# A change to a kernel

A Trainium2 kernel in Tile for eight cores. Each change is traced through the code before it is run; then its result is given, and at the end why.

## The inputs

From the reference program:

~~~python
D_MODEL = 1024
BATCH = 1
SEQ = 256
DEPTH = 2
GRID_W = 64
CTX_LEN = 256
D_MIX = D_MODEL
N_HEADS_MLA = 8
QK_NOPE_DIM = 64
QK_ROPE_DIM = 32
QK_HEAD_DIM = QK_NOPE_DIM + QK_ROPE_DIM
V_HEAD_DIM = 64
Q_LORA_RANK = 384
KV_LORA_RANK = 256
D_ATTN = N_HEADS_MLA * V_HEAD_DIM
D_CONV = D_MIX // 4
CONV_WIDTH = 31
D_POOL = D_MIX // 4
POOL_WINDOWS = (2, 4, 8, 16)
POOL_GROUP_DIM = D_POOL // len(POOL_WINDOWS)
ROPE_THETA = 10000.0
Q_BLOCK = 128
OFF_Q = 0
OFF_KV = OFF_Q + Q_LORA_RANK
OFF_KR = OFF_KV + KV_LORA_RANK
OFF_CONV = OFF_KR + QK_ROPE_DIM
OFF_POOL = OFF_CONV + 2 * D_CONV
D_IN = OFF_POOL + D_POOL
N_GROUPS = 4
EXPERTS_PER_GROUP = 8
N_EXPERTS = N_GROUPS * EXPERTS_PER_GROUP
TOP_K_IN_GROUP = 2
D_EXPERT = D_MODEL // 4
LN_EPS = 1e-5
RMS_EPS = 1e-6
DEEPNORM_ALPHA = (2 * DEPTH) ** 0.25
DEEPNORM_BETA = (8 * DEPTH) ** -0.25
kernel_name = "hymba_mla_conformer_pool_hmoe_diffusion_trunk"
~~~

The reference program's inputs, by name, type and shape, before any split over the cores:

~~~text
x: bfloat16 [1, 256, 1024]
c: bfloat16 [1, 1024]
ctx: bfloat16 [1, 256, 1024]
c_ctx: bfloat16 [1024]
w_ada: bfloat16 [2, 1024, 6144]
b_ada: bfloat16 [2, 6144]
w_in: bfloat16 [2, 1024, 1440]
g_q: bfloat16 [2, 384]
w_uq: bfloat16 [2, 384, 768]
g_kv: bfloat16 [2, 256]
w_ukv: bfloat16 [2, 256, 1024]
conv_w: bfloat16 [2, 31, 256]
conv_b: bfloat16 [2, 256]
conv_ln_g: bfloat16 [2, 256]
conv_ln_b: bfloat16 [2, 256]
pool_w: bfloat16 [2, 4, 64, 64]
pool_scale: bfloat16 [2, 256]
w_out: bfloat16 [2, 1024, 1024]
ln1_g: bfloat16 [2, 1024]
ln1_b: bfloat16 [2, 1024]
w_router_group: bfloat16 [2, 1024, 4]
b_router_group: bfloat16 [2, 4]
w_router_expert: bfloat16 [2, 1024, 32]
b_router_expert: bfloat16 [2, 32]
w_gate: bfloat16 [2, 32, 1024, 256]
w_up: bfloat16 [2, 32, 1024, 256]
w_down: bfloat16 [2, 32, 256, 1024]
ln2_g: bfloat16 [2, 1024]
ln2_b: bfloat16 [2, 1024]
~~~

## The kernel

This version passes the check below. Parts that the changes do not touch are left out, as marked.

~~~python
import numpy as np
import ml_dtypes
from concourse import mybir, bass
F32 = mybir.dt.float32
BF = mybir.dt.bfloat16
ACT = mybir.ActivationFunctionType
ALU = mybir.AluOpType
AX = mybir.AxisListType
RG = [list(range(8))]
ALPHA = float(4 ** 0.25)
SCALE = float(1.0 / np.sqrt(96.0))
WINDOWS = (2, 4, 8, 16)
# ... lines 13 to 15 left out
def _consts():
# ... lines 17 to 25 left out
    for r in range(8):
# ... lines 27 to 30 left out
        for g, w in enumerate(WINDOWS):
            lo = np.clip(pos - w // 2, 0, 255)
            hi = np.clip(pos + w // 2 - 1, 0, 255)
            cnt = (hi - lo + 1)
            inv[64 * (g % 2):64 * (g % 2) + 64, g // 2, :] = np.tile(1.0 / cnt, 2)[None, :]
            t = np.arange(256)
            M = ((t[:, None] >= lo[None]) & (t[:, None] <= hi[None])).astype(np.float32)
            M[pos, np.arange(32)] -= cnt
            for ty in range(2):
                A[ty, :, g, :, ty, :] = M.reshape(8, 32, 32).transpose(1, 0, 2)
# ... lines 41 to 64 left out
def kernel(tc, ins, outs):
# ... lines 66 to 72 left out
    V, S, G, T = nc.vector, nc.scalar, nc.gpsimd, nc.tensor
# ... lines 74 to 76 left out
    with ExitStack() as st:
        sb = st.enter_context(tc.sbuf_pool(name="sb", bufs=1))
# ... lines 79 to 82 left out
        wk = st.enter_context(tc.sbuf_pool(name="wk", bufs=1))
        wk2 = st.enter_context(tc.sbuf_pool(name="wk2", bufs=2))
        def bank(dt=F32):
            return pp.tile([128, 512], F32, tag="bank", name="bank") if dt == F32 else pp.tile([128, 1024], BF, tag="bank", name="bankb")
# ... lines 87 to 91 left out
        def exchange_all(jobs):
            with tc.collective(replica_groups=RG, shared_outs=[j[0] for j in jobs], sems=len(jobs)) as cc:
                sems = cc.sems
                incs = [cc.remote_dma_broadcast_einops(d, s_, remote_sem=sm, **pat) for (d, s_, pat), sm in zip(jobs, sems)]
                for (d, _, _), sm, inc in zip(jobs, sems, incs):
                    cc.wait_inc(sm, inc, acquire=[d])
        gate = [None]
        def load(out, in_):
            i = nc.sync.dma_start(out=out, in_=in_)
            if gate[0] is not None:
                tc.add_manual_dep(i.ins, gate[0].ins.name, SYNC, reason="gate")
# ... lines 103 to 108 left out
        identb = cb[:, 0:128]
# ... lines 110 to 112 left out
        def load_ada(l, part):
            n, off = (256, 0) if part == 0 else (512, 2048)
            if part and l == 0:
                ws = [wdp.tile([128, 4, n], BF, name="wada10", tag="wdn") for _ in range(2)]
            else:
                t = sb.tile([128, 8, n], BF, name=f"wada{part}{l}", tag="PY" if part else ("Pb" if l else "PT"))
                ws = [t[:, 0:4, :], t[:, 4:8, :]]
            src = ins["w_ada"][l, :, bass.ds(pid * n + off, n)].rearrange("(h k p) n -> h p k n", p=128, h=2)
            for h in range(2):
                load(ws[h][:], src[h]) if part and l == 0 else load(ws[h], src[h])
            w = [ws[k // 4][:, k % 4, :] for k in range(8)]
            b = sb.tile([1, n], BF, name=f"bada{part}{l}", tag=f"bada{part}")
            load(b[:], ins["b_ada"][l:l + 1, bass.ds(pid * n + off, n)])
            return w, b
# ... lines 127 to 133 left out
        adaw = {}
        adaw[0, 0] = load_ada(0, 0)
        xh = sb.tile([128, 512], BF, name="xh", tag="xh")
        for h in range(2):
            for ty, nm in enumerate(("x", "ctx")):
                load(xh[64 * h + 32 * ty:64 * h + 32 * ty + 32, :],
                     ins[nm][0, bass.ds(pid * 32, 32), 512 * h:512 * h + 512])
# ... lines 141 to 145 left out
        psc = bank(BF)
        T.transpose(psc[:, 0:16], crow[:], identb[0:16, 0:16])
# ... lines 148 to 150 left out
        S.activation(th[:], cT[:], ACT.Tanh, scale=0.5)
        sl = sb.tile([128, 16], F32, name="sl")
        V.scalar_tensor_tensor(sl[:], th[:], 1.0, cT[:], op0=ALU.add, op1=ALU.mult)
# ... lines 154 to 157 left out
        V.tensor_tensor(sT[:, :, 2:4], slv, sT[:, :, 0:2], op=ALU.subtract)
# ... lines 159 to 164 left out
        def ada_mm(l, part):
            w, b = adaw[l, part]
            n = 256 if part == 0 else 512
            hi = sb.tile([8, n], BF, name=f"ahi{part}", tag=f"ahi{part}")
            src = sb.tile([8, n], BF, name=f"asrc{part}", tag=f"asrc{part}")
            ps = bank()
# ... lines 171 to 173 left out
            S.activation(hi[:], ps[0:8, 0:n], ACT.Copy)
            return l, part, n, hi, src, ps
        def ada_job(mm, after=None):
            l, part, n, hi, src, ps = mm
            i = asrc_done[0] = V.scalar_tensor_tensor(src[:], hi[:], negm[:], ps[0:8, 0:n], op0=ALU.mult, op1=ALU.add)
# ... lines 179 to 186 left out
        def mod1_feat(l):
            ps = bank()
# ... lines 189 to 192 left out
            pv = ps[:, 0:32].rearrange("p (j v r t) -> p v r j t", j=2, v=2, r=4)
            mv = m[:].rearrange("p v (r j t) -> p v r j t", r=4, j=2)
            V.tensor_copy(mv[:, 0], pv[:, 0])
            V.tensor_scalar(mv[:, 1], pv[:, 1], 1.0, None, op0=ALU.add)
            return m
        def mod_bc(l):
            res = []
            for j in range(4):
                ps = bank()
                for h in range(2):
                    T.matmul(ps[64 * h:64 * h + 64, :], lhsT=selT[:, 2 * j + h, :], rhs=adaB[l][:],
                             start=True, stop=True)
                t = sb.tile([128, 512], F32, name=f"modbc{j}")
                S.activation(t[:], ps[:], ACT.Identity, bias=(1.0 if j == 2 else 0.0))
                res.append(t)
            return res
        def load_win(l):
# ... lines 210 to 213 left out
            if l == 0:
                ada_part(0, 0)
                gate[0] = asrc_done[0]
# ... lines 217 to 221 left out
        L[0]["w_in"] = load_win(0)[0]
        cf = sb.tile([128, 320], F32, name="cf")
        load(cf[:], cfd[bass.ds(pid, 1), :, :].rearrange("o p n -> (o p) n"))
        pairf = cf[:, 0:128]
        invc = cf[:, 128:256].rearrange("p (c t) -> p c t", c=2)
        cosT = cf[:, 256:288]
        sinT = cf[:, 288:320]
        identf_t = sb.tile([128, 128], F32, name="identf")
        V.tensor_copy(identf_t[:], identb)
        identf = identf_t[:]
        def load_small(l):
            d = L[l]
            def bc(nm, lo, np_, n, tile_):
                load(tile_[lo:lo + np_, 0:n], ins[nm][l:l + 1, 0:n].broadcast_to([np_, n]))
            gkv = sb.tile([128, 256], BF, name="gkv")
            bc("g_kv", 64, 64, 256, gkv)
            gq = sb.tile([64, 384], BF, name="gq")
            bc("g_q", 0, 64, 384, gq)
            w_uq = sb.tile([128, 3, 768], BF, name="w_uq")
            load(w_uq[:], ins["w_uq"][l].rearrange("(k p) n -> p k n", p=128))
# ... lines 242 to 244 left out
            for i, nm in enumerate(("conv_b", "conv_ln_g", "conv_ln_b")):
                load(cvp[:, i, :], ins[nm][l:l + 1, :].broadcast_to([64, 256]))
            pw = sb.tile([128, 2, 128], BF, name="pw")
            G.memset(pw[:], 0.0)
# ... lines 249 to 251 left out
            d.update(w_uq=w_uq, w_ukv=w_ukv, gq=gq, gkv=gkv, cvp=cvp, pw=pw)
# ... lines 253 to 259 left out
        def load_layer_b(l):
            d = L[l]
            lnp = sb.tile([128, 4, 512], BF, name="lnp")
            for i, nm in enumerate(("ln1_g", "ln1_b", "ln2_g", "ln2_b")):
                for h in range(2):
                    load(lnp[64 * h:64 * h + 64, i, :],
                         ins[nm][l:l + 1, 512 * h:512 * h + 512].broadcast_to([64, 512]))
# ... lines 267 to 273 left out
            G.tensor_copy(wr[:], wrb[:])
            rb = sb.tile([1, 36], F32, name="rb")
            G.tensor_copy(rb[:], rbb[:])
# ... lines 277 to 289 left out
        G.memset(ones64[:], 1.0)
        ones64 = ones64[:]
        mhalf = sb.tile([128, 1], F32, name="mhalf")
        G.memset(mhalf[:], -0.5)
        epsc = sb.tile([128, 3], F32, name="epsc")
        G.memset(epsc[:], 0.0)
        G.memset(epsc[:, 1:2], 1e-5)
        def rstd_of(var, p0, p1, scale, eps, nm):
            v = wk.tile([128, 1], F32, name=nm + "v")
            V.tensor_scalar(v[p0:p1], var, float(scale), float(eps), op0=ALU.mult, op1=ALU.add)
            r = wk.tile([128, 1], F32, name=nm + "r")
            G.tensor_tensor(r[p0:p1], v[p0:p1], mhalf[p0:p1], op=ALU.pow)
            return r
        warmsrc = sb.tile([128, 512], BF, name="warmsrc")
        for i in range(4):
            V.tensor_copy(warmsrc[:, 128 * i:128 * i + 128], identb)
        def warm(n, after=None):
            ps = bank()
            for i in range(n):
                m = T.matmul(ps[:], lhsT=identb, rhs=warmsrc[:], start=True, stop=True)
                if after is not None:
                    tc.add_manual_dep(m.ins, after.ins.name, SYNC, reason="warm")
        def prep_q(l):
# ... lines 313 to 318 left out
            psw = bank(BF)
            for pr in range(4):
                for c in range(2):
                    src = wkc[:, c, 128 * pr:128 * pr + 128]
                    T.transpose(psw[:, pr * 256 + c * 128:pr * 256 + c * 128 + 128], src, identb)
            wv = wukT[:].rearrange("p a b -> p (a b)")
            S.activation(wv[:, 0:512], psw[:, 0:512], ACT.Copy)
            V.tensor_copy(wv[:, 512:1024], psw[:, 512:1024])
            d["wukT"] = wukT
        def prep_conv(l):
            d = L[l]
            psd = bank(BF)
            for c in range(2):
                T.transpose(psd[:, c * 32:c * 32 + 32], d["cw"][0:32, c * 128:c * 128 + 128], identb[0:32, 0:32])
            cwT = sb.tile([128, 2, 32], F32, name="cwT")
            V.tensor_scalar(cwT[:, :, 0:31], psd[:, 0:64].rearrange("p (c n) -> p c n", c=2)[:, :, 0:31], 0.5, None, op0=ALU.mult)
            V.tensor_copy(cwT[:, :, 31:32], psd[:, 0:64].rearrange("p (c n) -> p c n", c=2)[:, :, 31:32])
            d["cwT"] = cwT
            d["diag"] = sb.tile([128, 2, 31, 128], BF, name="diag", tag="dg")
            d["taps"] = [(c, t) for c in range(2) for t in range(31)]
        def build_taps(l, eng, n, after=None):
            d = L[l]
            taps, d["taps"] = d["taps"][:n], d["taps"][n:]
            for c, t in taps:
                o, w = d["diag"][:, c, t, :], d["cwT"][:, c, t:t + 1]
                if eng == "S":
                    i = S.activation(o, identb, ACT.Copy, scale=w)
                else:
                    i = (V if eng == "V" else G).tensor_scalar(o, identb, w, None, op0=ALU.mult)
                if after is not None:
                    follow(after, i)
        def follow(*chain):
# ... lines 351 to 364 stand in the diff
        G.memset(UTg[:, 9, :], 0.0)
        ktsrc = sb.tile([128, 5, 64], BF, name="ktsrc")
        G.memset(ktsrc[:, 4, :], 0.0)
        def split_ps(hi, lo, ps):
            S.activation(hi, ps, ACT.Copy)
            return V.tensor_tensor(lo, ps, hi, op=ALU.subtract)
        def norm_stats(xin, psy, gate, nm, warms, mid=None):
            y = wk.tile([128, 512], F32, name="pn_y", tag="pn")
            i0 = V.tensor_tensor(y[:], psy[:], gate[:], op=ALU.mult)
            z = y
            if warms:
                warm(warms[0], i0)
            V.scalar_tensor_tensor(z[:], xin[:], ALPHA, y[:], op0=ALU.mult, op1=ALU.add)
            stt = wk.tile([128, 6], F32, name="pn_st")
            V.bn_stats(stt[:], z[:])
            mv = wk.tile([128, 3], F32, name="pn_mv")
            V.bn_aggr(mv[:, 0:2], stt[:])
            V.scalar_tensor_tensor(mv[:, 1:2], mv[:, 0:1], mv[:, 0:1], mv[:, 1:2], op0=ALU.mult, op1=ALU.add)
            V.tensor_scalar(mv[:, 2:3], mv[:, 0:1], -1.0, None, op0=ALU.mult)
            ps = bank()
            T.matmul(ps[:, 0:3], lhsT=pairf, rhs=epsc[:], start=True, stop=False)
            T.matmul(ps[:, 0:3], lhsT=pairf, rhs=mv[:], start=False, stop=True)
            if mid is not None:
                mid()
            mm = wk.tile([128, 3], F32, name="pn_mm", tag="mm" + nm)
            i1 = V.tensor_copy(mm[:], ps[:, 0:3])
            v = wk.tile([128, 1], F32, name="pn_v")
            v_ins = V.scalar_tensor_tensor(v[:], mm[:, 0:1], mm[:, 2:3], mm[:, 1:2], op0=ALU.mult, op1=ALU.add)
            r = wk.tile([128, 1], F32, name="pn_r", tag="r" + nm)
            G.tensor_tensor(r[:], v[:], mhalf[:], op=ALU.pow)
            if warms:
                warm(warms[1], i1)
            return z, mm, r, v_ins
        def norm_apply(zmr, lng, lnb, o, t=None, late=None, want_ins=False):
            z, mm, r, v_ins = zmr
            t = z if t is None else t
            i = V.scalar_tensor_tensor(t[:], z[:], mm[:, 0:1], lng, op0=ALU.subtract, op1=ALU.mult)
            tc.add_manual_dep(i.ins, (late or v_ins).ins.name, NOSYNC, reason="late")
            i = V.scalar_tensor_tensor(o[:], t[:], r[:], lnb, op0=ALU.mult, op1=ALU.add)
# ... lines 404 to 409 stand in the diff
            m1 = mod1[l]
            extra = sb.tile([128, 512], BF, name="extra")
            G.memset(extra[:], 0.0)
            psx = bank()
# ... lines 414 to 430 stand in the diff
                hT_lo = V.tensor_tensor(hT[:, k, 1, :], hfv[:, k], hT[:, k, 0, :], op=ALU.subtract)
# ... lines 432 to 437 stand in the diff
            for k in range(8):
                for hl in range(2):
                    s0 = dict(start=(k == 0 and hl == 0), stop=(k == 7 and hl == 1))
                    T.matmul(psA[64:128, 0:288], lhsT=hT[:, k, hl, :], rhs=w[:, k, 384:672], **s0)
# ... lines 442 to 453 stand in the diff
                r = wk.tile([128, nh, 32], F32, name=nm + "r")[p0:p0 + 64]
                sv = src3.rearrange("p n (a h i) -> p n a h i", a=2, h=2)
                rv = r.rearrange("p n (a h i) -> p n a h i", a=2, h=2)
                s5 = sinT[p0:p0 + 64].rearrange("p (a h i) -> p a h i", a=2, h=2)
                for h in range(2):
                    for a in range(2):
                        V.tensor_tensor(rv[:, :, a, h, :], sv[:, :, a, 1 - h, :],
                                        s5[:, a, h, :].unsqueeze(1).broadcast_to([64, nh, 8]), op=ALU.mult)
                rope_i[0] = V.tensor_tensor(o, o, r, op=ALU.add)
                return o
            rope_i = [None]
            kr = rope(psA[64:128, 256:288].unsqueeze(1), 1, "kr", 64)
            kr_i = rope_i[0]
            kr3 = wk.tile([128, 96], BF, name="kr3")
# ... lines 468 to 479 stand in the diff
            ktv = ktsrc[:, 0:4, :].rearrange("p (c h) t -> p c h t", c=2)
            split_ps(ktv[:, :, 0, :], ktv[:, :, 1, :], psk[:, 0:128].rearrange("p (c t) -> p c t", c=2))
# ... lines 482 to 494 stand in the diff
            psn = bank()
            for pr in range(4):
                for k in range(3):
                    for hl in range(2):
                        for b in range(2):
                            q_mm = T.matmul(psn[64 * b:64 * b + 64, 64 * pr:64 * pr + 64],
                                     lhsT=wq[:, k, 96 * (2 * pr + b):96 * (2 * pr + b) + 64], rhs=qnT[:, k, hl, :],
                                     start=(k == 0 and hl == 0), stop=(k == 2 and hl == 1))
            qnp = sb.tile([128, 2, 4, 64], BF, name="qnp")
            qnp_lo = split_ps(qnp[:, 0], qnp[:, 1], psn[:, 0:256].rearrange("p (a t) -> p a t", a=4))
            psr2 = bank()
            for k in range(3):
                for hl in range(2):
                    rr = wq[:, k, :].rearrange("p (h n) -> p h n", h=8)[:, :, 64:96]
                    T.matmul(psr2[0:64, 0:256], lhsT=qnT[:, k, hl, :], rhs=rr,
                             start=(k == 0 and hl == 0), stop=(k == 2 and hl == 1))
# ... lines 511 to 513 left out
            for b in range(2):
                ps = bank()
                for c in range(2):
                    for pr in range(4):
                        for hl in range(2):
                            o = (c * 4 + pr) * 64
                            qa_mm = T.matmul(ps[:, o:o + 64], lhsT=d["wukT"][64 * b:64 * b + 64, pr, 128 * c:128 * c + 128],
                                     rhs=qnp[64 * b:64 * b + 64, hl, pr, :], start=(hl == 0), stop=(hl == 1))
                pvs.append(ps[:].rearrange("p (c r t q) -> p c t r q", c=2, r=4, t=2))
            def qa_split(ty):
                for b in range(2):
                    split_ps(qa[b][:, 0, :, ty], qa[b][:, 1, :, ty], pvs[b][:, :, ty])
            qa_split(0)
            for k in range(8):
# ... lines 528 to 535 stand in the diff
            u2 = wk.tile([128, 256], F32, name="u2")
            u2_i = V.scalar_tensor_tensor(u2[64:128], tg[64:128], 1.0, psB[64:128, 0:256], op0=ALU.add, op1=ALU.mult)
            vsrc = sb.tile([128, 512], BF, name="vsrc")
            S.activation(vsrc[64:128, 0:256], cn[64:128], ACT.Copy)
            V.tensor_tensor(vsrc[64:128, 256:512], cn[64:128], vsrc[64:128, 0:256], op=ALU.subtract)
            pisrc = sb.tile([64, 512], BF, name="pisrc")
            split_ps(pisrc[:, 0:256], pisrc[:, 256:512], psB[0:64, 0:256])
            PIg = sb.tile([64, 8, 512], BF, name="PIg", tag="PY")
            follow(qnp_lo, u2_i)
            packs = [(0, 0), (0, 1)] if last else [(0, 0), (0, 1), (1, 0), (1, 1)]
            npk = len(packs)
            scores = {}
            def score_k(ty, b):
                n = 512 if ty == 0 else 256
                ps = scores[ty, b] = bank()
                i = 0
                for c in range(2):
                    for (qh, kh) in ((0, 0), (1, 0), (0, 1)):
                        rhs = KTg[:, :, c * 2 + kh, :] if ty == 0 else KTg[:, :, c * 2 + kh, 32:64]
                        T.matmul(ps[:, 0:n], lhsT=qa[b][:, qh, c, ty].rearrange("p r q -> p (r q)"), rhs=rhs,
                                 start=(i == 0), stop=False)
                        i += 1
            score_k(0, 0)
            psu = bank()
            for c in range(2):
                T.transpose(psu[:, 64 * c:64 * c + 64], u2[64:128, 128 * c:128 * c + 128], identf[64:128, 64:128])
            utsrc = sb.tile([128, 2, 2, 64], BF, name="utsrc")
            split_ps(utsrc[:, :, 0, :], utsrc[:, :, 1, :], psu[:, 0:128].rearrange("p (c t) -> p c t", c=2))
            qr = rope(psr2[0:64, 0:256].rearrange("p (n i) -> p n i", n=8), 8, "qr", 0)
            pst = bank()
            for h in range(8):
                T.transpose(pst[0:32, 64 * h:64 * h + 64], qr[:, h, :], identf[0:64, 0:64])
            exchange_all([
                (UTg[:, 1:9, :], utsrc[:].rearrange("p a b t -> p (a b t)"), dict(repeat="R p f -> S p R f")),
                (Vg[0:64], vsrc[64:128, :], dict(repeat="R p f -> S p R f")),
                (PIg[:], pisrc[:], dict(repeat="R p f -> S p R f"))])
            nc.sync.dma_start(out=Vg[64:128].rearrange("p (i b) f -> p i b f", b=2)[:, :, 0, :],
                              in_=Vg[0:64].rearrange("p (i b) f -> p i b f", b=2)[:, :, 1, :])
            score_k(0, 1)
            qrs = sb.tile([96, 2, 2, 4, 32], BF, name="qrs")
            def qr_split(ty):
                pv = pst[0:32, :].rearrange("p (r b t q) -> p t b r q", r=4, b=2, t=2)[:, ty]
                S.activation(qrs[0:32, ty], pv, ACT.Copy)
                S.activation(qrs[64:96, ty], pv, ACT.Copy)
                return V.tensor_tensor(qrs[32:64, ty], pv, qrs[0:32, ty], op=ALU.subtract)
            qr_split(0)
            if not last:
# ... lines 583 to 589 stand in the diff
                L[0]["poolA"] = L[1]["poolA"] = poolA
            mixT = sb.tile([128, 8, 2, 64], BF, name="mixT")
# ... lines 592 to 623 stand in the diff
                    for hl in range(2):
                        T.matmul(psc[64 * hl:64 * hl + 64, 128 * c:128 * c + 128],
                                 lhsT=uw[:, 2 * c + hl, t:t + 32, :].rearrange("p q t -> p (q t)"),
                                 rhs=d["diag"][:, c, t, :], start=(t == 0), stop=(t == 30))
            if not last:
                exchange_all([ada_job(ada_mm(0, 1), e1_last)])
            gate[0] = e1_last
            load_wout(l, 0, 4)
            load_layer_b(l)
            gate[0] = None
            PT = sb.tile([128, 4, 4, 128], BF, name="PT", tag="PT")
            for i in range(4):
                psp = bank(BF)
                for pk in range(npk):
                    T.transpose(psp[:, 128 * pk:128 * pk + 128], Pb[:, pk, 128 * i:128 * i + 128], identb)
                dst = PT[:, i, 0:npk, :].rearrange("p a b -> p (a b)")
                if i % 2:
                    follow(e1_last, V.tensor_copy(dst, psp[:, 0:128 * npk]))
                else:
                    S.activation(dst, psp[:, 0:128 * npk], ACT.Copy)
            psm = bank()
            for g in range(4):
                i = 0
                for s in range(8):
                    for hl in range(2):
                        a = 64 * (g % 2)
                        T.matmul(psm[a:a + 64, 64 * (g // 2):64 * (g // 2) + 64],
                                 lhsT=PIg[:, s, hl * 256 + g * 64:hl * 256 + g * 64 + 64], rhs=d["poolA"][:, g, s, :],
                                 start=(i == 0), stop=(i == 15))
                        i += 1
            gate[0] = e1_last
            if not last:
                load_cw(1)
                adaw[1, 1] = load_ada(1, 1)
                adaw[1, 0] = load_ada(1, 0)
            experts = load_experts(l, 0, 2)
            gate[0] = None
# ... lines 661 to 663 left out
            S.activation(pmh[:, 0], pm[:], ACT.Copy)
            V.tensor_tensor(pmh[:, 1], pm[:], pmh[:, 0], op=ALU.subtract)
            cl = wk.tile([64, 256], F32, name="cl")
            conv_last = V.tensor_tensor(cl[:], psc[64:128, 0:256], d["cvp"][:, 0, :], op=ALU.add)
            V.tensor_tensor(cl[:], psc[0:64, 0:256], cl[:], op=ALU.add)
            cst = wk.tile([64, 6], F32, name="cst")
            V.bn_stats(cst[:], cl[:])
            cmv = wk.tile([64, 2], F32, name="cmv")
            V.bn_aggr(cmv[:], cst[:])
            rc = rstd_of(cmv[:, 1:2], 0, 64, 1.0, 1e-5, "rc")
            V.scalar_tensor_tensor(cl[:], cl[:], cmv[:, 0:1], d["cvp"][:, 1, :], op0=ALU.subtract, op1=ALU.mult)
            V.scalar_tensor_tensor(cl[:], cl[:], rc[0:64], d["cvp"][:, 2, :], op0=ALU.mult, op1=ALU.add)
# ... lines 676 to 688 stand in the diff
                for i in range(4):
                    for hl in range(2):
                        T.matmul(ps[:, 0:128 * npk], lhsT=Vg[:, 2 * i, hl * 256 + c * 128:hl * 256 + c * 128 + 128],
                                 rhs=PT[:, i, 0:npk, :].rearrange("p a b -> p (a b)"),
                                 start=(i == 0 and hl == 0), stop=(i == 3 and hl == 1))
                t = sb.tile([128, 2, 4, 4, 32], BF, name=f"oT{c}", tag=f"oT{c}")
                split_ps(t[:, 0, 0:npk].rearrange("p a b q -> p (a b q)"),
                         t[:, 1, 0:npk].rearrange("p a b q -> p (a b q)"), ps[:, 0:128 * npk])
                oT.append(t)
                if c == 0:
                    psl = bank()
                    for c2 in range(2):
                        for hl in range(2):
                            T.matmul(psl[:, 64 * c2:64 * c2 + 64], lhsT=d["pw"][:, c2, :], rhs=pmh[:, hl, c2, :],
                                     start=(hl == 0), stop=(hl == 1))
                    pl = wk.tile([128, 2, 64], F32, name="pl")
                    for c2 in range(2):
# ... lines 706 to 728 stand in the diff
                    i = 0
                    for c in range(2):
                        for hl in range(2):
                            h = 2 * pr + b
                            rhs = oT[c][:, hl].rearrange("p (t b) r q -> p t b r q", t=2)[:, 0:nt, b, pr, :]
                            T.matmul(pso[64 * b:64 * b + 64, 64 * pr:64 * pr + 32 * nt],
                                     lhsT=d["w_ukv"][:, c, 128 * h + 64:128 * h + 128], rhs=rhs,
                                     start=(i == 0), stop=(i == 3))
                            i += 1
# ... lines 738 to 743 stand in the diff
            else:
                adas.append(ada_mm(1, 1))
                zmr = norm_stats(xf, psw, mod[0], "pn1", (2, 1), lambda: adas.append(ada_mm(1, 0)))
            h2 = wk.tile([128, 512], F32, name="h2", tag="hf")
            h2_last = norm_apply(zmr, mod[2][:], mod[1][:], h2, h2, want_ins=True)
            psh = bank()
            phv = psh[:].rearrange("p (h j t) -> p h j t", h=2, j=4)
            for j in range(4):
                T.transpose(phv[:, :, j, :], h2[:, 128 * j:128 * j + 128], identf)
            h2T = [sb.tile([128, 4, 64], F32, name="h2Ta", tag="hT"), wk.tile([128, 4, 64], F32, name="h2Tb", tag="u2")]
            S.activation(h2T[0][:].rearrange("p k t -> p (k t)"), psh[:, 0:256], ACT.Copy)
            V.tensor_copy(h2T[1][:].rearrange("p k t -> p (k t)"), psh[:, 256:512])
            hb = sb.tile([128, 512], BF, name="hb", tag="xh")
            G.tensor_copy(hb[:], h2[:])
            psg = bank()
# ... lines 759 to 771 left out
            V.tensor_tensor(em[:], lg[:, 4:36].rearrange("p (g e) -> p g e", g=4),
                            goh[:].unsqueeze(2).broadcast_to([128, 4, 8]), op=ALU.add)
# ... lines 774 to 777 left out
            if last:
# ... lines 779 to 781 left out
            psr = bank()
# ... lines 783 to 788 left out
            def make_sel(j):
                rk = rkm
                if j:
                    rk = wk.tile([128, 32], F32, name="rkj")
                    V.tensor_scalar(rk[:], rkm[:], -16.0 * j, None, op0=ALU.add)
                Sel = sb.tile([128, 2, 8, 2, 16], BF, name="Sel")
                for g in range(2):
                    V.tensor_tensor(Sel[:, g], rk[:].rearrange("p (r e) -> p r e", r=8)[:, :, 2 * g:2 * g + 2].unsqueeze(3).broadcast_to([128, 8, 2, 16]),
                                    iotab.unsqueeze(1).unsqueeze(1).broadcast_to([128, 8, 2, 16]), op=ALU.is_equal)
                return Sel
            def dispatch(Sel, warm_it=False, more=()):
                srcs = sb.tile([128, 2, 8, 8, 32], BF, name="srcs", tag="VH")
                Hcs = sb.tile([128, 2, 8, 8, 32], BF, name="Hcs", tag="KD")
                Hc, jobs = [], []
                for g in range(2):
                    srcg = srcs[:, g]
                    for jj in range(2):
                        b2 = [bank(), bank()]
# ... lines 807 to 811 left out
                        for h in range(2):
# ... lines 813 to 817 left out
                            else:
                                S.activation(o, i, ACT.Copy)
# ... lines 820 to 823 left out
                if warm_it:
                    warm(9)
                exchange_all(list(more) + jobs)
                return Hc
            def combine_weights():
# ... lines 829 to 831 left out
                S.activation(gex[:], lg[:, 0:4], ACT.Exp, bias=gm[:, 1:2], accum_out=gs[:, 0:1])
# ... lines 833 to 835 left out
                S.activation(t2[:], t8[:, 0:2], ACT.Exp, bias=nv1[:], accum_out=gs[:, 1:2])
# ... lines 837 to 840 left out
                V.reciprocal(dn[:], dn[:])
# ... lines 842 to 846 left out
            def sel_weighted(Sel, cmbb, nm="SelWT"):
                SelW = sb.tile([64, 4, 8, 16], BF, name="SelW")
                for g in range(2):
                    V.tensor_tensor(SelW[:, 2 * g:2 * g + 2].rearrange("p e r s -> p r e s"), Sel[0:64, g],
                                    cmbb[0:64, :].rearrange("p (r e) -> p r e", r=8)[:, :, 2 * g:2 * g + 2].unsqueeze(3).broadcast_to([64, 8, 2, 16]),
                                    op=ALU.mult)
                psT = bank(BF)
                for e in range(4):
                    T.transpose(psT[:, 64 * e:64 * e + 64], SelW[:, e].rearrange("p r s -> p (r s)"), identb[0:64, 0:64])
                SelWT = sb.tile([128, 4, 64], BF, name=nm)
                S.activation(SelWT[:].rearrange("p e t -> p (e t)"), psT[:, 0:256], ACT.Copy)
# ... lines 858 to 861 left out
            def run_experts(experts, Hc, again=False, mid=None):
                Yd, jobs = [], []
                ys = sb.tile([128, 2, 2, 1024], BF, name="ys", tag="PY")
                if again:
                    ydt = sb.tile([128, 2, 2, 1024], BF, name="ydf", tag="VH")
                    yds = [ydt[:, 0], ydt[:, 1]]
                else:
                    yds = [sb.tile([128, 2, 1024], BF, name=f"yds{g}", tag=["PT", "Pb"][g])[:] for g in range(2)]
                hids = {}
                def up(e):
                    g, ee = e // 2, e % 2
                    wgt, wup, wdn = experts[e]
                    ps = bank()
# ... lines 875 to 881 left out
                    S.activation(t[:], ps[:, 0:256], ACT.Tanh, scale=0.5)
                    i = V.scalar_tensor_tensor(t[:], t[:], 1.0, ps[:, 0:256], op0=ALU.add, op1=ALU.mult)
# ... lines 884 to 888 left out
                def down(e):
                    y, ee = ys[:, e // 2], e % 2
                    for h in range(2):
                        ps = bank()
# ... lines 893 to 897 left out
                        else:
                            S.activation(y[:, ee, 512 * h:512 * h + 512], ps[:], ACT.Copy)
# ... lines 900 to 916 left out
            def gather(SelWT, Yd, more=None):
                ps = bank()
                if more is not None:
                    T.matmul(ps[:], lhsT=identb, rhs=more[:], start=True, stop=False)
# ... lines 921 to 928 left out
            call = sb.tile([1, 8, 2], F32, name="call")
            Hc = dispatch(Sel, True, [(call[:], cmx[:], dict(repeat="R p f -> S p R f"))] + ada_jobs)
            vmx = wk.tile([1, 1], F32, name="vmx")
            V.reduce_max(vmx[:], call[:].rearrange("p a b -> p (a b)"), axis=AX.X)
            vmi = wk.tile([1, 1], mybir.dt.int32, name="vmi")
            V.tensor_copy(vmi[:], vmx[:])
            cmbb = combine_weights()
# ... lines 936 to 942 stand in the diff
            def mid():
                mid_res.append(sel_weighted(Sel, cmbb))
                if not last:
                    mod1[1] = mod1_feat(1)
                mid_res.append(nc.values_load(vmi[0:1, 0:1], min_val=0, max_val=64))
            Yd = run_experts(experts, Hc, mid=mid)
            warm(7)
            SelWT, most = mid_res
            if not last:
                gate[0] = first_mul[0]
                L[1]["w_in"], rest = load_win(1)
                gate[0] = None
            with tc.If(most > 16):
                for j in range(1, 4):
                    Sel = make_sel(j)
                    Hcf = dispatch(Sel)
                    SelWTf = sel_weighted(Sel, cmbb, "SelWTf")
                    Ydf = run_experts(load_experts(l), Hcf, True)
                    V.tensor_tensor(extra[:], extra[:], gather(SelWTf, Ydf)[:], op=ALU.add)
            psy = gather(SelWT, Yd, extra)
            if not last:
                gate[0] = ys_last[0]
# ... lines 965 to 973 stand in the diff
        G.memset(latmask[:], 0.0)
        G.memset(latmask[0:32], 1.0)
        G.memset(latmask[64:96], 1.0)
        latmask = latmask[:]
        x2 = layer(0, xf)
        fin = layer(1, x2)
        fgs = [sb.tile([32, 8, 512], BF, name=f"fg{h}", tag=["VH", "PY"][h]) for h in range(2)]
# ... lines 981 to 983 left out
~~~

## The check

Each version is built for the chip and then run in the instruction-level simulator with its race detector on. The run must end, and the outputs must be finite and agree with the reference within bounds. A version can fail by a data race, a semaphore race, a deadlock, NaN or inf, wrong values, a read of memory that it has not written, or a refusal by the build. The simulator fills memory that was never written with NaN and refuses most reads of bytes that still belong to an earlier tile. Tile gives a tile its slot at its first write; tiles of one tag take their slots in the order in which the code first writes them, while other ready work may be reordered; a deadlock over slots is found when the kernel is built.

## Change 1, to the kernel above

~~~diff
--- before.py
+++ after.py
@@ -351,14 +351,13 @@
             for a, b in zip(chain, chain[1:]):
                 tc.add_manual_dep(b.ins, a.ins.name, NOSYNC, reason="order")
         load_small(0)
-        adaw[0, 1] = load_ada(0, 1)
         gate[0] = None
         xf = sb.tile([128, 512], F32, name="xf0", tag="xx")
         S.activation(xf[:], xh[:], ACT.Copy)
         prep_conv(0)
-        for eng, n in (("V", 10), ("S", 5), ("V", 11), ("S", 5), ("V", 11), ("S", 5), ("V", 10), ("S", 5)):
-            build_taps(0, eng, n)
-        warm(14)
+        build_taps(0, "V", 10)
+        build_taps(0, "S", 6)
+        warm(6)
         mod1 = [mod1_feat(0), None]
         UTg = sb.tile([128, 10, 256], BF, name="UTg")
         G.memset(UTg[:, 0, :], 0.0)
@@ -404,6 +403,7 @@
             return i if want_ins else o
         Pbs = [sb.tile([128, 4, 512], BF, name="Pb0", tag="Pb"), None]
         G.memset(Pbs[0][:, 2:4, :], 0.0)
+        mod_next = [None]
         def layer(l, xf):
             d = L[l]
             last = l == 1
@@ -414,17 +414,19 @@
             pxv = psx[:].rearrange("p (h j t) -> p h j t", h=2, j=4)
             for j in range(4):
                 x_tr = T.transpose(pxv[:, :, j, :], xf[:, 128 * j:128 * j + 128], identf)
-            if last:
-                warm(4, x_tr)
+            warm(4, x_tr)
             hT = sb.tile([128, 8, 2, 64], BF, name="hT", tag="hT")
             hf = wk.tile([128, 512], F32, name="hf", tag="hf")
             px3 = psx[:].rearrange("p (a q) -> p a q", q=32)
             hf3 = hf[:].rearrange("p (a q) -> p a q", q=32)
             hfv = hf[:].rearrange("p (k t) -> p k t", k=8)
+            hf_i = None
             for q in range(2):
                 a, k = slice(8 * q, 8 * q + 8), slice(4 * q, 4 * q + 4)
-                V.tensor_tensor(hf3[:, a], px3[:, a], m1[:, 1, a].unsqueeze(2).broadcast_to([128, 8, 32]), op=ALU.mult)
-                V.tensor_tensor(hf3[:, a], hf3[:, a], m1[:, 0, a].unsqueeze(2).broadcast_to([128, 8, 32]), op=ALU.add)
+                i = V.tensor_tensor(hf3[:, a], px3[:, a], m1[:, 1, a].unsqueeze(2).broadcast_to([128, 8, 32]), op=ALU.mult)
+                if q:
+                    follow(hf_i, i)
+                hf_i = V.tensor_tensor(hf3[:, a], hf3[:, a], m1[:, 0, a].unsqueeze(2).broadcast_to([128, 8, 32]), op=ALU.add)
                 S.activation(hT[:, k, 0, :], hfv[:, k], ACT.Copy)
             for q in range(2):
                 k = slice(4 * q, 4 * q + 4)
@@ -432,6 +434,10 @@
             if last:
                 build_taps(1, "V", 8, hT_lo)
                 build_taps(1, "S", 8)
+            else:
+                build_taps(0, "V", 20, hT_lo)
+                build_taps(0, "S", 12)
+                build_taps(0, "G", 14)
             w = d["w_in"]
             psA = bank()
             psB = pp1.tile([128, 512], F32, tag="long", name="psB")
@@ -442,12 +448,12 @@
                     T.matmul(psA[0:64, 0:384], lhsT=hT[:, k, hl, :], rhs=w[:, k, 0:384], **s0)
             ckv = psA[64:128, 0:256]
             junk = wk.tile([128, 384], F32, name="junk")
+            ssq = wk.tile([128, 1], F32, name="ssq")
+            S.activation(junk[0:64, 0:384], psA[0:64, 0:384], ACT.Square, accum_out=ssq[0:64])
+            rq = rstd_of(ssq[0:64], 0, 64, 1.0 / 384, 1e-6, "rq")
             ssk = wk.tile([128, 1], F32, name="ssk")
             S.activation(junk[64:128, 0:256], ckv, ACT.Square, accum_out=ssk[64:128])
             rk = rstd_of(ssk[64:128], 64, 128, 1.0 / 256, 1e-6, "rk")
-            ssq = wk.tile([128, 1], F32, name="ssq")
-            S.activation(junk[0:64, 0:384], psA[0:64, 0:384], ACT.Square, accum_out=ssq[0:64])
-            rq = rstd_of(ssq[0:64], 0, 64, 1.0 / 384, 1e-6, "rq")
             def rope(src3, nh, nm, p0):
                 o = wk.tile([128, nh, 32], F32, name=nm + "o")[p0:p0 + 64]
                 V.tensor_tensor(o, src3, cosT[p0:p0 + 64].unsqueeze(1).broadcast_to([64, nh, 32]), op=ALU.mult)
@@ -468,12 +474,22 @@
             kr3_0 = V.tensor_copy(kr3[64:128, 0:32], kr[:, 0, :])
             V.tensor_copy(kr3[64:128, 32:64], kr[:, 0, :])
             kr3_i = V.tensor_tensor(kr3[64:128, 64:96], kr[:, 0, :], kr3[64:128, 0:32], op=ALU.subtract)
+            qn = wk.tile([64, 384], F32, name="qn")
+            qn_i = V.scalar_tensor_tensor(qn[:], psA[0:64, 0:384], rq[0:64], d["gq"][:], op0=ALU.mult, op1=ALU.mult)
             cn = wk.tile([128, 256], F32, name="cn")
             cn_i = V.scalar_tensor_tensor(cn[64:128], ckv, rk[64:128], d["gkv"][64:128, :], op0=ALU.mult, op1=ALU.mult)
-            qn = wk.tile([64, 384], F32, name="qn")
-            qn_i = V.scalar_tensor_tensor(qn[:], psA[0:64, 0:384], rq[0:64], d["gq"][:], op0=ALU.mult, op1=ALU.mult)
-            follow(cn_i, kr_i)
-            follow(kr3_i, qn_i)
+            follow(qn_i, cn_i, kr3_0)
+            KTg = sb.tile([128, 8, 5, 64], BF, name="KTg", tag="KD")
+            Vg = sb.tile([128, 8, 512], BF, name="Vg", tag="VH")
+            psq = bank()
+            for c in range(3):
+                q_tr = T.transpose(psq[:, 64 * c:64 * c + 64], qn[:, 128 * c:128 * c + 128], identf[0:64, 0:64])
+            if not last:
+                gate[0] = q_tr
+                adaw[0, 1] = load_ada(0, 1)
+                gate[0] = None
+            qnT = sb.tile([128, 3, 2, 64], BF, name="qnT")
+            qnT_lo = split_ps(qnT[:, :, 0, :], qnT[:, :, 1, :], psq[:, 0:192].rearrange("p (c t) -> p c t", c=3))
             psk = bank()
             for c in range(2):
                 T.transpose(psk[:, 64 * c:64 * c + 64], cn[64:128, 128 * c:128 * c + 128], identf[64:128, 64:128])
@@ -482,13 +498,6 @@
             psr = bank(BF)
             T.transpose(psr[0:96, 0:64], kr3[64:128, :], identb[64:128, 64:128])
             S.activation(ktsrc[0:96, 4, :], psr[0:96, 0:64], ACT.Copy)
-            KTg = sb.tile([128, 8, 5, 64], BF, name="KTg", tag="KD")
-            Vg = sb.tile([128, 8, 512], BF, name="Vg", tag="VH")
-            psq = bank()
-            for c in range(3):
-                q_tr = T.transpose(psq[:, 64 * c:64 * c + 64], qn[:, 128 * c:128 * c + 128], identf[0:64, 0:64])
-            qnT = sb.tile([128, 3, 2, 64], BF, name="qnT")
-            qnT_lo = split_ps(qnT[:, :, 0, :], qnT[:, :, 1, :], psq[:, 0:192].rearrange("p (c t) -> p c t", c=3))
             exchange_all([(KTg[:], ktsrc[:], dict(repeat="R p a f -> S p R a f"))])
             prep_q(l)
             wq = d["w_uq"]
@@ -528,8 +537,8 @@
                 for hl in range(2):
                     s0 = dict(start=(k == 0 and hl == 0), stop=(k == 7 and hl == 1))
                     i = T.matmul(psB[64:128, :], lhsT=hT[:, k, hl, :], rhs=w[:, k, 672:1184], **s0)
-                    if k >= 4:
-                        follow(qa_mm if k >= 6 else q_mm, i)
+                    if k >= 4 + 2 * (not last):
+                        follow(q_mm if k == 4 + 2 * (not last) else qa_mm, i)
                     T.matmul(psB[0:64, 0:256], lhsT=hT[:, k, hl, :], rhs=w[:, k, 1184:1440], **s0)
             tg = wk.tile([128, 256], F32, name="tg")
             S.activation(tg[64:128], psB[64:128, 256:512], ACT.Tanh, scale=0.5)
@@ -583,7 +592,7 @@
                 qa_split(1)
                 qr_i = qr_split(1)
             if last:
-                mod = mod_bc(l)
+                mod = mod_next[0]
             if not last:
                 poolA = sb.tile([64, 4, 8, 64], BF, name="poolA")
                 load(poolA[:], cad[bass.ds(pid, 1), :, :].rearrange("o p (g s t) -> (o p) g s t", g=4, s=8))
@@ -592,32 +601,46 @@
             if last:
                 G.memset(mixT[:, 0:4, :, 32:64], 0.0)
             Pb = Pbs[0] if not last else sb.tile([128, 4, 512], BF, name="Pb1", tag="Pb")
-            for (ty, b) in packs:
-                pk = ty * 2 + b
+            sm = {}
+            def softmax_a(ty, b):
                 n = 512 if ty == 0 else 256
-                if ty:
-                    score_k(ty, b)
                 ps = scores[ty, b]
                 rhs = KTg[0:96, :, 4, :] if ty == 0 else KTg[0:96, :, 4, 32:64]
                 T.matmul(ps[:, 0:n], lhsT=qrs[:, ty, b].rearrange("p r q -> p (r q)"), rhs=rhs, start=False, stop=True)
                 mx = wk2.tile([128, 1], F32, name="mx")
                 V.reduce_max(mx[:], ps[:, 0:n], axis=AX.X)
                 nm = wk2.tile([128, 1], F32, name="nmx")
-                V.tensor_scalar(nm[:], mx[:], -SCALE, None, op0=ALU.mult)
+                i = V.tensor_scalar(nm[:], mx[:], -SCALE, None, op0=ALU.mult)
                 den = wk2.tile([128, 1], F32, name="den")
                 pe = wk2.tile([128, 512], BF, name="pexp")
                 S.activation(pe[:, 0:n], ps[:, 0:n], ACT.Exp, scale=SCALE, bias=nm[:], accum_out=den[:])
+                sm[ty, b] = den, pe
+                return i
+            def softmax_b(ty, b):
+                den, pe = sm[ty, b]
                 rden = wk2.tile([128, 1], F32, name="rden")
-                V.reciprocal(rden[:], den[:])
+                i = V.reciprocal(rden[:], den[:])
                 if ty == 0:
-                    V.tensor_scalar(Pb[:, pk, :], pe[:], rden[:], None, op0=ALU.mult)
+                    V.tensor_scalar(Pb[:, b, :], pe[:], rden[:], None, op0=ALU.mult)
                 else:
-                    pb_i = V.tensor_scalar(Pb[:, pk, :].rearrange("p (s t) -> p s t", s=8)[:, :, 32:64],
+                    V.tensor_scalar(Pb[:, 2 + b, :].rearrange("p (s t) -> p s t", s=8)[:, :, 32:64],
                                     pe[:, 0:256].rearrange("p (s t) -> p s t", s=8), rden[:], None, op0=ALU.mult)
+                return i
+            softmax_a(0, 0)
+            nm_i = softmax_a(0, 1)
             uw = sb.tile([128, 4, 62, 2], BF, name="uw")
             for (off, a, b_, lo) in ((0, 17, 32, 0), (1, 0, 32, 15), (2, 0, 15, 47)):
                 src = UTg[:, bass.ds(pid + off, 1), :].rearrange("p o (a t q) -> p (o a) q t", q=32, t=2)
                 e1_last = V.tensor_copy(uw[:, :, lo:lo + b_ - a, :], src[:, :, a:b_, :])
+                follow(nm_i, e1_last)
+            follow(e1_last, softmax_b(0, 0))
+            softmax_b(0, 1)
+            if not last:
+                for b in range(2):
+                    score_k(1, b)
+                    softmax_a(1, b)
+                for b in range(2):
+                    softmax_b(1, b)
             psc = pp1.tile([128, 512], F32, tag="long", name="psc")
             for c in range(2):
                 for t in range(31):
@@ -676,13 +699,20 @@
             ct = wk.tile([64, 256], F32, name="ct")
             S.activation(ct[:], cl[:], ACT.Tanh, scale=0.5)
             V.scalar_tensor_tensor(ct[:], ct[:], 1.0, cl[:], op0=ALU.add, op1=ALU.mult)
-            V.tensor_scalar(ct[:], ct[:], 0.5, None, op0=ALU.mult)
             if not last:
                 mod = mod_bc(l)
             lnb2 = wk.tile([128, 512], F32, name="lnb2", tag="pn")
             G.tensor_tensor(lnb2[:], d["lnp"][:, 1, :], mod[2][:], op=ALU.mult)
             G.tensor_tensor(mod[1][:], mod[1][:], lnb2[:], op=ALU.add)
             G.tensor_tensor(mod[2][:], mod[2][:], d["lnp"][:, 0, :], op=ALU.mult)
+            def conv_out():
+                pscT = bank()
+                for c2 in range(2):
+                    T.transpose(pscT[:, 64 * c2:64 * c2 + 64], ct[:, 128 * c2:128 * c2 + 128], identf[0:64, 0:64])
+                hi, lo = [mixT[:, 4:6, h, :].rearrange("p c (t q) -> p c t q", t=2) for h in range(2)]
+                pv = pscT[:, 0:128].rearrange("p (c q t) -> p c t q", c=2, t=2)
+                S.activation(hi, pv, ACT.Copy, scale=0.5)
+                V.scalar_tensor_tensor(lo, pv, 0.5, hi, op0=ALU.mult, op1=ALU.subtract)
             oT = []
             for c in range(2):
                 ps = bank()
@@ -706,23 +736,24 @@
                         V.tensor_scalar(pl[:, c2, :], psl[:, 64 * c2:64 * c2 + 64], d["cwT"][:, c2, 31:32], None, op0=ALU.mult)
                     S.activation(mixT[:, 6:8, 0, :], pl[:], ACT.Copy)
                     V.tensor_tensor(mixT[:, 6:8, 1, :], pl[:], mixT[:, 6:8, 0, :], op=ALU.subtract)
-                    pscT = bank()
-                    for c2 in range(2):
-                        T.transpose(pscT[:, 64 * c2:64 * c2 + 64], ct[:, 128 * c2:128 * c2 + 128], identf[0:64, 0:64])
-                    split_ps(mixT[:, 4:6, 0, :].rearrange("p c (t q) -> p c t q", t=2), mixT[:, 4:6, 1, :].rearrange("p c (t q) -> p c t q", t=2), pscT[:, 0:128].rearrange("p (c q t) -> p c t q", c=2, t=2))
+                    if not last:
+                        conv_out()
             gate[0] = conv_last
             experts += load_experts(l, 2, 4)
             gate[0] = None
             nt = npk // 2
             psw = pp1.tile([128, 512], F32, tag="long", name="psw")
+            k_end = 5 if last else 3
             def wout(ks):
                 for k in ks:
                     for hl in range(2):
                         for h in range(2):
                             T.matmul(psw[64 * h:64 * h + 64, :], lhsT=mixT[:, k, hl, :],
                                      rhs=d["w_out"][:, k, 512 * h:512 * h + 512],
-                                     start=(k == 6 and hl == 0), stop=(k == 3 and hl == 1))
-            wout((6, 7, 4, 5))
+                                     start=(k == 6 and hl == 0), stop=(k == k_end and hl == 1))
+            if not last:
+                prep_conv(1)
+            wout((6, 7) if last else (6, 7, 4, 5))
             pso = bank()
             for b in range(2):
                 for pr in range(4):
@@ -738,6 +769,9 @@
             pov = pso[:, 0:256].rearrange("p (r t) -> p r t", r=4)[:, :, 0:32 * nt]
             split_ps(mixT[:, 0:4, 0, 0:32 * nt], mixT[:, 0:4, 1, 0:32 * nt], pov)
             wout((0, 1, 2, 3))
+            if last:
+                conv_out()
+                wout((4, 5))
             adas = []
             if last:
                 zmr = norm_stats(xf, psw, mod[0], "pn1", (3, 4))
@@ -936,7 +970,6 @@
             x1 = norm_apply(zmr, d["lnp"][:, 0, :], d["lnp"][:, 1, :], sb.tile([128, 512], F32, name="x1"), late=ev_last[0])
             mid_res = []
             if not last:
-                prep_conv(1)
                 build_taps(1, "V", 16)
                 build_taps(1, "S", 14)
                 build_taps(1, "G", 16)
@@ -965,9 +998,11 @@
                 rest(2, 4)
                 load_small(1)
                 gate[0] = None
-            if not last:
+            if last:
+                zmr = norm_stats(x1, psy, mod[3], "pn2", None)
+            else:
                 warm(7)
-            zmr = norm_stats(x1, psy, mod[3], "pn2", None if last else (0, 5))
+                zmr = norm_stats(x1, psy, mod[3], "pn2", (0, 1), lambda: mod_next.__setitem__(0, mod_bc(1)))
             xo = sb.tile([128, 512], BF, name="fin", tag="xh") if last else sb.tile([128, 512], F32, name="x2", tag="xx")
             return norm_apply(zmr, d["lnp"][:, 2, :], d["lnp"][:, 3, :], xo)
         latmask = sb.tile([128, 1], F32, name="latmask")
~~~

### Trace

1. Hunks in order.
- Setup: `load_ada(0, 1)` leaves; taps before the layer fall to 10 V + 6 S; `warm(6)`.
- `mod_next` list added.
- Layer head: `warm(4, x_tr)` in both layers (tag "bank"); a `follow` between the two `hf` halves.
- Layer 0 builds 20 V, 12 S and 14 G taps (`diag`, tag "dg").
- `ssq`/`rq` precede `ssk`/`rk`; `qn` precedes `cn`; `follow(qn_i, cn_i, kr3_0)`; psq and `qnT` precede psk; `load_ada(0, 1)` gated on `q_tr`.
- The psB `follow` indices change.
- Layer 1 takes `mod_next[0]`.
- Softmax splits into `softmax_a` and `softmax_b`; the `uw` copies sit between.
- The 0.5 on `ct` moves into `conv_out`; layer 1 runs `wout((4, 5))` last with `k_end`.
- `prep_conv(1)` moves ahead of `wout`.
- The last norm of layer 0 runs `mod_bc(1)` through `mid`.

2. Are all taps built? `d["taps"]` holds 2 x 31 = 62. Layer 0: 10 + 6 = 16 before the layer, 20 + 12 + 14 = 46 inside, 62 in all. Layer 1: 16 + 14 + 16 at the end of layer 0 and 8 + 8 in layer 1, again 62. Every `diag[:, c, t, :]` is written ahead of the conv matmuls in code. The G taps read `identb` and `cwT`, both SBUF, so GpSimd, which cannot touch PSUM, is legal there, in the form layer 1 already uses.

3. `follow(hf_i, i)`: at q = 0 the branch is skipped, so `None` is never passed. At q = 1 the multiply comes after the add of q = 0 on the same engine, with no data dependence backwards. The 20 V taps follow `hT_lo`, which depends on no tap.

4. Does `follow(qn_i, cn_i, kr3_0)` close a cycle? `qn_i` needs `rq`, hence `ssq` and psA; `cn_i` needs `rk`; `kr3_0` needs the rope on psA[64:128]. Neither `qn_i` nor `cn_i` needs `kr`. The two old `follow` lines, which put `kr_i` after `cn_i` and `qn_i` after `kr3_i`, are gone, so the reversed order meets no opposite edge. `junk` halves are on partitions 0-63 and 64-127, disjoint.

5. psq is now written before psk. psq needs `qn`, psk needs `cn`; both come from psA, whose readers need neither bank. The data waits are Tile's own, so removing NOSYNC edges removes no synchronisation.

6. `adaw[0, 1] = load_ada(0, 1)` now stands behind `gate[0] = q_tr`. Its first reader is `ada_mm(0, 1)` after the conv matmuls, in the branch `if not last`, so the entry exists. The tiles of tag "wdn" are still first written ahead of `load_experts(l, 0, 2)`. Could the gated load on `nc.sync` block something that `q_tr` needs? `q_tr` needs `qn`, hence `w_in`, `gq` and the constants, all loaded earlier in code. `prep_q` uses weights from `load_small(0)`, also earlier. No loop of waits.

7. psB loop. Layer 0: k = 6 follows `q_mm`, k = 7 follows `qa_mm`, k = 0 to 5 are free. Layer 1: k = 4 follows `q_mm`, 5 to 7 follow `qa_mm`. `qa_mm` needs `qnp` and `wukT`, never psB; `follow(qnp_lo, u2_i)` points the same way. psB is in its own "long" bank, so its group is not cleared by another `start`.

8. Softmax slots, with wk2 at bufs=2. `softmax_a(0, 0)` and `(0, 1)` take both slots of `den` and `pexp`. `softmax_b(0, 0)` and `(0, 1)` read them, in code before `softmax_a(1, 0)` writes a third `den`. The third and fourth then wait for readers that precede them. Had the ty 1 halves come before those `b` calls there would be a deadlock; they do not. Order on V: nm(0,1), three `uw` copies, the reciprocal of (0,0). The copies need UTg, whose exchange sends `utsrc` and does not need the nm; the nm needs `KTg` and `qrs`. No return edge.

9. Pack indices: old `pk = ty*2 + b` gives 0, 1, 2, 3; new `b` and `2 + b` give the same. Layer 1 has two packs, and PT reads `0:npk` with npk = 2. `score_k(1, b)` opens its group with `start=(i == 0)` in its own bank and `softmax_a(1, b)` closes it; `qa_split(1)` and `qr_split(1)` precede both. `pb_i` is no longer bound; no printed line reads it.

10. `conv_out`: `hi` is bf16(0.5 pv), `lo` is 0.5 pv - hi, which replaces the removed multiply exactly in meaning. `pv` is [128, 2, 2, 32] and both outputs are too. The vector instruction has one PSUM input (`pv`) and one SBUF input (`hi`), so the rule in the Trainium skill's PSUM page, at most one tensor input from PSUM, is kept. No other printed line reads `ct` with the old scale.

11. `wout` groups. Layer 0: 6, 7, 4, 5, 0, 1, 2, 3; start at k = 6, stop at k = 3. Layer 1: 6, 7, 0-3, 4, 5; stop at k_end = 5. mixT[:, 4:6] is written by `conv_out` ahead of `wout((4, 5))` in both layers. The start clears bits once per 64-partition half at k = 6, hl = 0; the two halves are different quadrants. Other transposes in between use other banks.

12. Does `prep_conv(1)` overwrite layer 0's `cwT` while in use? `cwT` has one slot. Layer 0's last reader is the `pl` line with `d["cwT"][:, c2, 31:32]`, inside the oT loop and so earlier in code; Tile makes the new write wait for it. All layer 0 taps are built by then. `L[1]["cw"]` comes from `load_cw(1)`, issued earlier in layer 0; its body is left out. The new `diag` is only first written by `build_taps(1, "V", 16)`, after the conv matmuls of layer 0. The `psd` transposes need only that load, gated on `e1_last`, so the tensor queue does not wait on its own later work.

13. `mod_bc(1)` in `mid`. Are modbc0-3 of layer 0 still needed? `mod[0]` is read in pn1, `mod[1]` and `mod[2]` by the G folds and `h2`, `mod[3]` by `i0` in the same `norm_stats`, before `mid()`. Every reader precedes the rewrite, so the single slots are released without a circle. `adaB[1]`: both `ada_mm(1, ·)` results are appended before the dispatch that carries `ada_jobs`; the lines forming `ada_jobs` are left out, but `mod1_feat(1)` already runs after that dispatch. Banks: the norm's `ps` stays live while four more are taken, each emptied by one ScalarE copy independent of `mm`, so they rotate.

14. `warm(0, i0)` writes nothing, so its bank never takes a slot. Layer 1's `mod = mod_next[0]` is set at the end of layer 0, before `layer(1, x2)`; its first use as an operand, the `lnb2` multiply, comes later.

15. Weighing: no step reached a failure. The riskiest new access is the rewrite of the modbc tiles at the end of layer 0; `i0 = V.tensor_tensor(y[:], psy[:], gate[:], op=ALU.mult)`, standing before `mid()`, closes it. Next is the early `cwT` rewrite, closed by the `pl` line. What remains uncertain is left-out code: the bank count and the body of `load_cw`. The forecast is a pass.

Verdict before the run: it passes the check (chance of passing: 86 in 100).

### Result

The version was refused by the build.

~~~text
AssertionError: scalar_tensor_tensor: in0 lowers to [[512, 128], [64, 2], [1, 2], [2, 32]], which has 3 free dimensions of more than one element; the compiler back end takes at most two besides the partition dimension (contiguous dimensions merge: slice or rearrange the operand so that they do, or issue one scalar_tensor_tensor per outer index) (the compiler back end: "ScalarTensorTensor instruction requires 2D or 3D inputs")
~~~

## Trying a fix

The message names `in0` of a `scalar_tensor_tensor` with three free dimensions, where two are allowed. That is `pv` in `conv_out`. `pscT` has rows of 512 elements on 128 partitions, which gives [512, 128]; `"p (c q t) -> p c t q"` gives c [64, 2], t [1, 2] and q [2, 32]. Stepping q by 2 inside t by 1 cannot merge, nor can c with either. The old `split_ps` passed this view to `tensor_tensor`; the new `V.scalar_tensor_tensor(lo, pv, 0.5, hi, ...)` set the fault off. The instruction has to be issued once per c, leaving [1, 2] and [2, 32]. The `mixT` slices then merge to 64 elements. This keeps the halving folded in and the token order that `mixT` needs. The other printed `scalar_tensor_tensor` lines use flat operands.

~~~diff
--- before.py
+++ after.py
@@ -713,5 +713,6 @@
                 pv = pscT[:, 0:128].rearrange("p (c q t) -> p c t q", c=2, t=2)
                 S.activation(hi, pv, ACT.Copy, scale=0.5)
-                V.scalar_tensor_tensor(lo, pv, 0.5, hi, op0=ALU.mult, op1=ALU.subtract)
+                for c2 in range(2):
+                    V.scalar_tensor_tensor(lo[:, c2], pv[:, c2], 0.5, hi[:, c2], op0=ALU.mult, op1=ALU.subtract)
             oT = []
             for c in range(2):
~~~

Each of the two instructions now has an `in0` of two free dimensions, and `lo[:, c2]` and `hi[:, c2]` merge to one. Together they write the same 128 columns with the same values, and no tile or bank is added. The remaining risk is a fault hidden behind the refusal, since the build stopped in layer 0: the bank rotation in the last norm, the gated `load_ada(0, 1)` or the early `prep_conv(1)`. None shows a waiting cycle, so a pass is likely. Chance of passing: 86 in 100.

The patched version passed the check.

The run confirms that one instruction per c cures the refusal, and no other fault showed; the patched version was not run on a chip. It gives up only the single instruction for `lo`. "has to be issued once per c" is too strong: once per t would also do. "nor can c with either" holds only in the written order: c, at step 64, would merge with q if they stood side by side.

## Why change 1 failed

The rule that decides comes from the message: the operands of `scalar_tensor_tensor` may have at most two free dimensions of more than one element, once contiguous ones are merged. Equal shapes do not show this, because merging depends on the steps. Before the change the same interleaved view went through `split_ps`, whose vector instruction is `tensor_tensor`, with 0.5 already applied to `ct`; that version was built.

On a chip. The build refuses this version, so no program exists and nothing reaches a chip.

The trace in hindsight. Step 10 went wrong. It visited the right line, noted that "`pv` is [128, 2, 2, 32] and both outputs are too", and tested only the rule of one PSUM tensor input. It took equal shapes as enough, without writing out the steps or asking how many free dimensions the instruction accepts.

The printed code gave a warning: the other printed `scalar_tensor_tensor` calls, such as those on `u2`, `cl`, `ct` and `qn`, have plain rows. Putting another instruction in place of `tensor_tensor` made the earlier build no evidence for this view.

Step 15 then ranked the rewrites of the modbc tiles and `cwT` as the riskiest accesses and passed over this new instruction. Recounted, the taps in step 2 (62 per layer) and the `wout` order in step 11 hold. The aside in step 8, that the ty 1 halves placed before the `b` calls would be a deadlock, does not follow: `softmax_b(0, 0)` needs its own `den` and `pe` and is ordered after the `uw` copies, none of which needs a ty 1 half, and Tile may run such ready work ahead of a first write that waits for a slot. Its conclusion about the printed order stands, and the patched version passed with that order.

To carry over. When a change adds a `scalar_tensor_tensor` or gives one a new view, write out each operand's steps and counts, merge the contiguous dimensions, and check that at most two free ones of more than one element remain.
